# SwiGLU gate projection recast as seven block products per pair of column chunks, with up and down projections run as generators interleaved with them and PSUM banks re-divided

A Trainium2 kernel in Tile, reviewed for correctness before it was run.

## The reference

~~~python
import jax, jax.numpy as jnp
from jax import lax
import numpy as np
D_MODEL = 2048
BATCH = 1
SEQ = 256
DEPTH = 1
GRID_W = 64
PLE_DIM = 256
D_ATTN = D_MODEL // 2
D_CONV = D_MODEL - D_ATTN
N_HEADS = 8
HEAD_DIM = D_ATTN // N_HEADS
N_CONV_GROUPS = 8
CONV_W = 3
WIN_ROWS_MAX = 8
WIN_COLS = 16
D_FF = 5632
RMS_EPS = 1e-6
D_IN = 3 * D_ATTN + 3 * D_CONV
kernel_name = 'hybrid_natten_shortconv_macaron_block'
def _rmsnorm(x, g):
    x32 = x.astype(jnp.float32)
    y = x32 * lax.rsqrt(jnp.mean(x32 * x32, axis=-1, keepdims=True) + RMS_EPS)
    return (y * g.astype(jnp.float32)).astype(x.dtype)
def _group_rmsnorm(x, g, n_groups):
    b, s, c = x.shape
    xg = x.reshape(b, s, n_groups, c // n_groups).astype(jnp.float32)
    y = xg * lax.rsqrt(jnp.mean(xg * xg, axis=-1, keepdims=True) + RMS_EPS)
    return (y.reshape(b, s, c) * g.astype(jnp.float32)).astype(x.dtype)
def _swiglu(x, wg, wu, wd):
    return (jax.nn.silu(x @ wg) * (x @ wu)) @ wd
def _neighbourhood_attention(q, k, v, rpb):
    b, s, h, dh = q.shape
    rows = s // GRID_W
    kr = min(WIN_ROWS_MAX, rows)
    r = jnp.arange(rows)
    row_start = jnp.clip(r - kr // 2, 0, rows - kr)
    row_idx = row_start[:, None] + jnp.arange(kr)[None, :]
    c = jnp.arange(GRID_W)
    col_start = jnp.clip(c - WIN_COLS // 2, 0, GRID_W - WIN_COLS)
    in_win = (c[None, :] >= col_start[:, None]) & (c[None, :] < col_start[:, None] + WIN_COLS)
    qg = q.reshape(b, rows, GRID_W, h, dh)
    kg = k.reshape(b, rows, GRID_W, h, dh)[:, row_idx]
    vg = v.reshape(b, rows, GRID_W, h, dh)[:, row_idx]
    scores = jnp.einsum('brqhd,brkwhd->bhrqkw', qg, kg).astype(jnp.float32) * (dh ** -0.5)
    rel_r = row_idx - r[:, None]
    rel_c = jnp.clip(c[None, :] - c[:, None], -(WIN_COLS - 1), WIN_COLS - 1)
    bias = rpb[:, rel_r[:, None, :, None] + (WIN_ROWS_MAX - 1),
               rel_c[None, :, None, :] + (WIN_COLS - 1)]
    scores = scores + bias.astype(jnp.float32)[None]
    scores = jnp.where(in_win[:, None, :], scores, -1e30)
    probs = jax.nn.softmax(scores, axis=(-2, -1))
    out = jnp.einsum('bhrqkw,brkwhd->brqhd', probs.astype(v.dtype), vg)
    return out.reshape(b, s, h * dh)
def _short_conv(u, w, bias):
    s = u.shape[1]
    pad = CONV_W // 2
    up = jnp.pad(u, ((0, 0), (pad, CONV_W - 1 - pad), (0, 0)))
    y = up[:, 0:s] * w[0]
    for j in range(1, CONV_W):
        y = y + up[:, j:j + s] * w[j]
    return y + bias
def setup_inputs(seed: int = 0) -> dict:
    key = jax.random.key(seed)
    ks = jax.random.split(key, 24)
    f32 = jnp.float32
    def nrm(k, shape, scale):
        return jax.random.normal(k, shape, f32) * scale
    def gain(k, shape):
        return 1.0 + 0.02 * jax.random.normal(k, shape, f32)
    L, D = DEPTH, D_MODEL
    return {
        'x': nrm(ks[0], (BATCH, SEQ, D), 1.0),
        'p': nrm(ks[1], (DEPTH, BATCH, SEQ, PLE_DIM), 1.0),
        'ffn1_norm': gain(ks[2], (L, D)),
        'ffn1_wg': nrm(ks[3], (L, D, D_FF), D ** -0.5),
        'ffn1_wu': nrm(ks[4], (L, D, D_FF), D ** -0.5),
        'ffn1_wd': nrm(ks[5], (L, D_FF, D), D_FF ** -0.5),
        'mix_norm': gain(ks[6], (L, D)),
        'w_in': nrm(ks[7], (L, D, D_IN), D ** -0.5),
        'rpb': nrm(ks[8], (L, N_HEADS, 2 * WIN_ROWS_MAX - 1, 2 * WIN_COLS - 1), 0.1),
        'conv_w': nrm(ks[9], (L, CONV_W, D_CONV), CONV_W ** -0.5),
        'conv_b': nrm(ks[10], (L, D_CONV), 0.01),
        'attn_out_norm': gain(ks[11], (L, D_ATTN)),
        'conv_out_norm': gain(ks[12], (L, D_CONV)),
        'w_out': nrm(ks[13], (L, D_ATTN + D_CONV, D), (D_ATTN + D_CONV) ** -0.5),
        'ffn2_norm': gain(ks[14], (L, D)),
        'ffn2_wg': nrm(ks[15], (L, D, D_FF), D ** -0.5),
        'ffn2_wu': nrm(ks[16], (L, D, D_FF), D ** -0.5),
        'ffn2_wd': nrm(ks[17], (L, D_FF, D), D_FF ** -0.5),
        'ple_norm': gain(ks[18], (L, D)),
        'ple_w_gate': nrm(ks[19], (L, D, D), D ** -0.5),
        'ple_w_proj': nrm(ks[20], (L, PLE_DIM, D), PLE_DIM ** -0.5),
        'final_norm': gain(ks[21], (D,)),
    }
def reference(x, p, ffn1_norm, ffn1_wg, ffn1_wu, ffn1_wd, mix_norm, w_in, rpb, conv_w, conv_b,
              attn_out_norm, conv_out_norm, w_out, ffn2_norm, ffn2_wg, ffn2_wu, ffn2_wd,
              ple_norm, ple_w_gate, ple_w_proj, final_norm):
    b, s, _ = x.shape
    splits = [D_ATTN, 2 * D_ATTN, 3 * D_ATTN, 3 * D_ATTN + D_CONV, 3 * D_ATTN + 2 * D_CONV]
    h = x
    for i in range(DEPTH):
        h = h + 0.5 * _swiglu(_rmsnorm(h, ffn1_norm[i]), ffn1_wg[i], ffn1_wu[i], ffn1_wd[i])
        a = _rmsnorm(h, mix_norm[i])
        z = a @ w_in[i]
        q, k, v, gate_b, gate_c, u = jnp.split(z, splits, axis=-1)
        q = q.reshape(b, s, N_HEADS, HEAD_DIM)
        k = k.reshape(b, s, N_HEADS, HEAD_DIM)
        v = v.reshape(b, s, N_HEADS, HEAD_DIM)
        y_attn = _neighbourhood_attention(q, k, v, rpb[i])
        y_conv = gate_b * _short_conv(gate_c * u, conv_w[i], conv_b[i])
        mixed = jnp.concatenate([
            _group_rmsnorm(y_attn, attn_out_norm[i], N_HEADS),
            _group_rmsnorm(y_conv, conv_out_norm[i], N_CONV_GROUPS)], axis=-1)
        h = h + mixed @ w_out[i]
        h = h + 0.5 * _swiglu(_rmsnorm(h, ffn2_norm[i]), ffn2_wg[i], ffn2_wu[i], ffn2_wd[i])
        g = jax.nn.sigmoid(_rmsnorm(h, ple_norm[i]) @ ple_w_gate[i])
        h = h + g * (p[i] @ ple_w_proj[i])
    return _rmsnorm(h, final_norm)
_first_inputs = setup_inputs
def setup_inputs(seed=0):
    import zlib
    import numpy as np
    out = dict(_first_inputs(seed))
    spreads = {}
    factors = {'ffn1_norm': 5.02,
     'conv_b': 8.0,
     'attn_out_norm': 5.999,
     'conv_out_norm': 5.987,
     'ffn2_norm': 8.0,
     'ple_norm': 8.0,
     'final_norm': 2.763}
    for name, (base, spread) in spreads.items():
        noise = np.random.default_rng([zlib.crc32(name.encode()), seed]).standard_normal(out[name].shape)
        drawn = base * np.exp(spread * noise) if base else spread * noise
        out[name] = __import__('jax').numpy.asarray(drawn.astype(out[name].dtype))
    for name, factor in factors.items():
        out[name] = (out[name] * factor).astype(out[name].dtype)
    return out
_narrow_inputs = setup_inputs
def setup_inputs(seed=0):
    out = dict(_narrow_inputs(seed))
    wider = {'attn_out_norm': 5.97,
     'conv_out_norm': 5.98,
     'ple_norm': 12.0,
     'ple_w_gate': 3.52,
     'final_norm': 3.11}
    for name, times in wider.items():
        mean = out[name].mean()
        out[name] = (mean + times * (out[name] - mean)).astype(out[name].dtype)
    return out
_drawn_inputs = setup_inputs
def setup_inputs(seed=0):
    import zlib
    import numpy as np
    out = dict(_drawn_inputs(seed))
    spreads = {}
    factors = {}
    for name, (base, spread) in spreads.items():
        noise = np.random.default_rng([zlib.crc32(name.encode()), seed]).standard_normal(out[name].shape)
        drawn = base * np.exp(spread * noise) if base else spread * noise
        out[name] = __import__('jax').numpy.asarray(drawn.astype(out[name].dtype))
    for name, factor in factors.items():
        out[name] = (out[name] * factor).astype(out[name].dtype)
    return out
~~~

## The kernel before

This version passed the check below.

~~~python
from collections import deque
from contextlib import ExitStack
from functools import partial
import concourse.bass as bass
import concourse.tile as tile
from concourse import mybir
from concourse.masks import make_identity
from concourse._compat import with_exitstack
F32 = mybir.dt.float32
F32R = mybir.dt.float32r
BF16 = mybir.dt.bfloat16
AF = mybir.ActivationFunctionType
ALU = mybir.AluOpType
AX = mybir.AxisListType
PSUM = bass.MemoryType.PSUM
P = 128
D = 2048
DFF = 5632
KT = D // P
NC = D // 512
SEQ = 256
EPS = 1e-6
SCALE = 128.0 ** -0.5
NWARM = 9
COL = dict(ffn1=0, mix=16, ffn2=32, ple=48, attn=64, conv=72, cb=80, cw=88)
NCOL = 112
@with_exitstack
def block_kernel(ctx, tc, x, xT, pT, cols, fin, bias, mask,
                 wg1, wu1, wd1, win, wout, wg2, wu2, wd2, wpg, wpp, out):
    nc = tc.nc
    cpool = ctx.enter_context(tc.tile_pool(name="const", bufs=1))
    wpool = ctx.enter_context(tc.tile_pool(name="weights", bufs=1))
    work = ctx.enter_context(tc.tile_pool(name="work", bufs=2))
    small = ctx.enter_context(tc.tile_pool(name="small", bufs=4))
    psum = ctx.enter_context(tc.tile_pool(name="psum", bufs=4, space=PSUM))
    def act(out, in_, func=AF.Copy, **kw):
        nc.scalar.activation(out=out, in_=in_, func=func, **kw)
    stt = nc.vector.scalar_tensor_tensor
    tt = nc.vector.tensor_tensor
    def f(ap):
        return ap.bitcast(F32)
    col = cpool.tile([P, NCOL], F32, name="col")
    nc.sync.dma_start(out=col, in_=cols)
    ident = cpool.tile([P, P], F32, name="ident")
    make_identity(nc, ident)
    warm = cpool.tile([P, 1], F32, name="warm")
    nc.gpsimd.memset(warm, 1.0)
    act(warm, warm, AF.Silu)
    warm2 = work.tile([P, 512], BF16, tag="junk", name="warm2", bufs=1)
    nc.vector.memset(warm2, 0.0)
    wps = psum.tile([P, 512], F32, tag="tr", name="warm_ps")
    for i in range(NWARM):
        nc.tensor.matmul(wps, lhsT=warm2[:, 0:P], rhs=warm2, start=i == 0, stop=i == NWARM - 1)
    mhalf = cpool.tile([P, 8], F32, name="mhalf")
    nc.gpsimd.memset(mhalf, -0.5)
    h = [cpool.tile([P, D], F32, name=f"h{t}") for t in range(2)]
    aTh = [cpool.tile([P, 4, SEQ], F32R, name=f"aTh{c}") for c in range(4)]
    aTl = [cpool.tile([P, 4, SEQ], F32R, name=f"aTl{c}") for c in range(4)]
    def tr_ps(name):
        return psum.tile([P, 512], F32, tag="tr", name=name)
    def big(j, name):
        return (work.tile([P, 4, SEQ], F32R, tag=f"gh{j}", name=name + "h", bufs=1),
                work.tile([P, 4, SEQ], F32R, tag=f"gl{j}", name=name + "l", bufs=1))
    def wk(name):
        return work.tile([P, 512], F32, tag="wk", name=name, bufs=WK)
    WK = 9
    def fetch(src, name):
        raw = wpool.tile([P, 2048], F32, tag="raw", name=f"raw_{name}", bufs=4)
        nc.sync.dma_start(out=raw, in_=src)
        return raw
    def split(raw, o, name, parts=1):
        hi = wpool.tile([P, 1024], F32R, tag="whi", name=f"whi_{name}", bufs=5)
        lo = wpool.tile([P, 1024], F32R, tag="wlo", name=f"wlo_{name}", bufs=5)
        n = 1024 // parts
        for i in range(parts):
            sl = slice(i * n, (i + 1) * n)
            rsl = slice(o + i * n, o + (i + 1) * n)
            act(hi[:, sl], raw[:, rsl])
            tt(out=lo[:, sl], in0=raw[:, rsl], in1=f(hi[:, sl]), op=ALU.subtract)
        return hi, lo
    def mm3(ps, xh, xl, wh, wl, first, last):
        nc.tensor.matmul(ps, lhsT=xh, rhs=wh, start=first, stop=False)
        nc.tensor.matmul(ps, lhsT=xh, rhs=wl, start=False, stop=False)
        nc.tensor.matmul(ps, lhsT=xl, rhs=wh, start=False, stop=last)
    queue = deque()
    def pump(n=1):
        for _ in range(min(n, len(queue))):
            queue.popleft()()
    def unit(w, n, name, lhs, flush_at=None, starting=False, hook=None):
        ps = [psum.tile([P, 512], F32, tag="mm", name=f"{name}_{t}") for t in range(2)]
        ng = 4 if flush_at is not None else len(lhs)
        for g in range(ng):
            if g == flush_at:
                pump(len(queue))
            if starting:
                raw = wpool.tile([P, 2048], F32, tag="raw", name=f"raw_{name}_{g}", bufs=4)
                m = 1 if g == 0 else 2
                for i in range(0, 4, m):
                    load_xT(g, i, m)
                    isl = slice(i * 512, (i + m) * 512)
                    nc.sync.dma_start(out=raw[:, isl], in_=w[n, g][:, isl])
            else:
                raw = fetch(w[n, g], f"{name}_{g}")
                if hook is not None:
                    hook(g)
            xh, xl = lhs[g]
            for s in range(2):
                hi, lo = split(raw, s * 1024, f"{name}_{g}_{s}", 2 if starting else 1)
                for j in range(2):
                    k = s * 2 + j
                    kk = g * 4 + k
                    for t in range(2):
                        tsl = slice(t * P, (t + 1) * P)
                        mm3(ps[t], xh[:, k, tsl], xl[:, k, tsl],
                            hi[:, j * 512:(j + 1) * 512], lo[:, j * 512:(j + 1) * 512],
                            kk == 0, kk == ng * 4 - 1)
                pump()
        return ps
    aT = list(zip(aTh, aTl))
    def split_ps(ps, hi, lo):
        act(hi, ps)
        tt(out=lo, in0=ps, in1=f(hi), op=ALU.subtract)
    stats = {}
    nslot = {}
    def square_stat(which, i, t, o=None, n=512):
        if o is None:
            o = i * 512
        if (which, t) not in stats:
            stats[which, t] = small.tile([P, 5], F32, tag=f"ss{t}", name=f"ss_{which}_{t}", bufs=2)
            nslot[which, t] = 0
        nslot[which, t] += 1
        junk = work.tile([P, 512], F32, tag="junk", name=f"junk_{which}_{i}_{t}", bufs=1)
        act(junk[:, 0:n], h[t][:, o:o + n], AF.Square, accum_out=stats[which, t][:, i:i + 1])
    def rstd_of(which, only=None):
        nm = f"{which}_{only}"
        tsel = (0, 1) if only is None else (only,)
        n = len(tsel)
        s = small.tile([P, n], F32, tag="sm", name=f"sm_{nm}")
        for i, t in enumerate(tsel):
            nc.vector.tensor_reduce(out=s[:, i:i + 1], in_=stats[which, t][:, 0:nslot[which, t]],
                                    op=ALU.add, axis=AX.X)
        s2 = small.tile([P, n], F32, tag="sm2", name=f"sm2_{nm}")
        nc.vector.tensor_scalar(out=s2, in0=s, scalar1=1.0 / D, scalar2=EPS,
                                op0=ALU.mult, op1=ALU.add)
        r = small.tile([P, n], F32, tag="rstd", name=f"rstd_{nm}", bufs=4)
        nc.gpsimd.tensor_tensor(out=r, in0=s2, in1=mhalf[:, 0:n], op=ALU.pow)
        return r
    def next_aT(which, c, p):
        ps = tr_ps(f"trh_{which}_{c}_{p}")
        for kk in range(2):
            k = p * 2 + kk
            for t in range(2):
                nc.tensor.transpose(ps[:, kk * 256 + t * P:kk * 256 + (t + 1) * P],
                                    h[t][:, c * 512 + k * P:c * 512 + (k + 1) * P], ident)
        for kk in range(2):
            k = p * 2 + kk
            g = col[:, COL[which] + c * 4 + k:COL[which] + c * 4 + k + 1]
            act(aTh[c][:, k, :], ps[:, kk * 256:(kk + 1) * 256], scale=g)
            stt(out=aTl[c][:, k, :], in0=ps[:, kk * 256:(kk + 1) * 256], scalar=g,
                in1=f(aTh[c][:, k, :]), op0=ALU.mult, op1=ALU.subtract)
    def finish_chunk(which, c):
        for p in range(2):
            queue.append(partial(next_aT, which, c, p))
        for t in range(2):
            square_stat(which, c, t)
    xraw = {}
    def load_xT(c, k0, n):
        if c not in xraw:
            xraw[c] = work.tile([P, 4, SEQ], F32, tag="y", name=f"xT_{c}", bufs=2)
        raw = xraw[c]
        nc.sync.dma_start(out=raw[:, k0:k0 + n, :],
                          in_=xT[c].rearrange("p (k s) -> p k s", k=4)[:, k0:k0 + n, :])
        for k in range(k0, k0 + n):
            g = col[:, c * 4 + k:c * 4 + k + 1]
            act(aTh[c][:, k, :], raw[:, k, :], scale=g)
            stt(out=aTl[c][:, k, :], in0=raw[:, k, :], scalar=g, in1=f(aTh[c][:, k, :]),
                op0=ALU.mult, op1=ALU.subtract)
    def load_x(g):
        if g in (1, 2):
            t = g - 1
            nc.sync.dma_start(out=h[t], in_=x[t * P:(t + 1) * P, :])
            for c in range(4):
                square_stat("ffn1", c, t)
    def transpose_pair(z, p, name):
        ps = tr_ps(f"{name}_{p}")
        for kk in range(2):
            for t in range(2):
                nc.tensor.transpose(ps[:, kk * 256 + t * P:kk * 256 + (t + 1) * P],
                                    z[t][:, (p * 2 + kk) * P:(p * 2 + kk + 1) * P], ident)
        return ps.rearrange("p (k s) -> p k s", k=2)
    def pair_major(z, p, name, dst):
        hi, lo = dst
        tp = transpose_pair(z, p, name)
        split_ps(tp, hi[:, 2 * p:2 * p + 2, :], lo[:, 2 * p:2 * p + 2, :])
    def swiglu(nm, nxt, wg, wu, wd, first):
        rstd = None
        chunk = 0
        for third, cnt in enumerate((4, 4, 3)):
            gs = []
            for j in range(cnt):
                fc = chunk + j
                pg = unit(wg, fc, f"{nm}g{fc}", aT, starting=first and fc == 0)
                if first and fc == 0:
                    pu = unit(wu, fc, f"{nm}u{fc}", aT, hook=load_x)
                if rstd is None:
                    rstd = rstd_of(nm)
                sg = []
                for t in range(2):
                    s = wk(f"{nm}sg{fc}_{t}")
                    act(s, pg[t], AF.Silu, scale=rstd[:, t:t + 1])
                    sg.append(s)
                if not (first and fc == 0):
                    pu = unit(wu, fc, f"{nm}u{fc}", aT)
                gt = []
                for t in range(2):
                    g = wk(f"{nm}gt{fc}_{t}")
                    stt(out=g, in0=pu[t], scalar=rstd[:, t:t + 1], in1=sg[t],
                        op0=ALU.mult, op1=ALU.mult)
                    gt.append(g)
                dst = big(j, f"{nm}g{fc}")
                for p in range(2):
                    queue.append(partial(pair_major, gt, p, f"{nm}gT{fc}", dst))
                gs.append(dst)
            last = third == 2
            wdt = wd[:, chunk:chunk + cnt]
            chunk += cnt
            for c in range(4):
                po = unit(wdt, c, f"{nm}d{third}_{c}", gs)
                for t in range(2):
                    hs = h[t][:, c * 512:(c + 1) * 512]
                    stt(out=hs, in0=po[t], scalar=0.5, in1=hs, op0=ALU.mult, op1=ALU.add)
                if last:
                    finish_chunk(nxt, c)
    swiglu("ffn1", "mix", wg1, wu1, wd1, True)
    rstd = rstd_of("mix")
    def evict_scaled(ps, name):
        z = []
        for t in range(2):
            zt = wk(f"{name}_{t}")
            act(zt, ps[t], scale=rstd[:, t:t + 1])
            z.append(zt)
        return z
    def group_norm(y, gcol, j, slot, name):
        yn = [None, None]
        def normalise(t):
            ps = tr_ps(f"yt_{name}_{t}")
            ss = small.tile([P, 4], F32, tag="gs", name=f"gs_{name}_{t}")
            for g in range(4):
                gsl = slice(g * P, (g + 1) * P)
                nc.tensor.transpose(ps[:, gsl], y[:, g, t * P:(t + 1) * P], ident)
            junk = work.tile([P, 512], F32, tag="junk", name=f"gj_{name}_{t}", bufs=1)
            for g in range(4):
                gsl = slice(g * P, (g + 1) * P)
                act(junk[:, gsl], ps[:, gsl], AF.Square, accum_out=ss[:, g:g + 1])
            s2 = small.tile([P, 4], F32, tag="gs2", name=f"gs2_{name}_{t}")
            nc.vector.tensor_scalar(out=s2, in0=ss, scalar1=1.0 / 128, scalar2=EPS,
                                    op0=ALU.mult, op1=ALU.add)
            r = small.tile([P, 4], F32, tag="gr", name=f"gr_{name}_{t}")
            nc.gpsimd.tensor_tensor(out=r, in0=s2, in1=mhalf[:, 0:4], op=ALU.pow)
            yn[t] = wk(f"yn_{name}_{t}")
            tt(out=yn[t].rearrange("p (g c) -> p g c", g=4),
               in0=ps.rearrange("p (g c) -> p g c", g=4),
               in1=r.unsqueeze(2).broadcast_to([P, 4, P]), op=ALU.mult)
        def gained(p):
            if p == 0:
                mixed[slot] = big(j, f"m_{name}")
            mh, ml = mixed[slot]
            tp = transpose_pair(yn, p, f"yn_{name}")
            for i in range(2):
                k = p * 2 + i
                g = col[:, gcol + k:gcol + k + 1]
                act(mh[:, k, :], tp[:, i, :], scale=g)
                stt(out=ml[:, k, :], in0=tp[:, i, :], scalar=g, in1=f(mh[:, k, :]),
                    op0=ALU.mult, op1=ALU.subtract)
        def both():
            normalise(0)
            normalise(1)
        return [both, lambda: None, partial(gained, 0), partial(gained, 1)]
    msk = cpool.tile([P, 64], F32, name="msk")
    nc.sync.dma_start(out=msk, in_=mask)
    mixed = [None] * 4
    def head_major(z, j, name, dst):
        def step(p):
            if p == 0:
                dst.append(big(j, name))
            pair_major(z, p, f"{name}T", dst[0])
        queue.append(partial(step, 0))
        queue.append(partial(step, 1))
    def attention(c):
        qd, kd = [], []
        head_major(evict_scaled(unit(win, c, f"q{c}", aT), f"q{c}"), 2, f"q{c}", qd)
        head_major(evict_scaled(unit(win, 2 + c, f"k{c}", aT), f"k{c}"), 3, f"k{c}", kd)
        prob = {}
        ots = {}
        phl = {}
        y = work.tile([P, 4, SEQ], F32, tag="y", name=f"ya{c}", bufs=2)
        def scores(pr, t):
            nm = f"{c}_{pr}_{t}"
            (qh, ql), (kh, kl) = qd[0], kd[0]
            bm = work.tile([P, 512], F32, tag="bm", name=f"bm_{nm}", bufs=2)
            nc.sync.dma_start(out=bm, in_=bias[t, c * 2 + pr])
            nc.gpsimd.tensor_tensor(out=bm.rearrange("p (a b) -> p a b", b=64),
                                    in0=bm.rearrange("p (a b) -> p a b", b=64),
                                    in1=msk.unsqueeze(1).broadcast_to([P, 8, 64]),
                                    op=ALU.add)
            ps = tr_ps(f"s_{nm}")
            for i in range(2):
                hd = pr * 2 + i
                tsl = slice(t * P, (t + 1) * P)
                mm3(ps[:, i * 256:(i + 1) * 256], qh[:, hd, tsl], ql[:, hd, tsl],
                    kh[:, hd, :], kl[:, hd, :], True, True)
            s = wk(f"sc_{nm}")
            stt(out=s, in0=ps, scalar=SCALE, in1=bm, op0=ALU.mult, op1=ALU.add)
            mx = small.tile([P, 2], F32, tag="mx", name=f"mx_{nm}")
            nc.vector.tensor_reduce(out=mx, in_=s.rearrange("p (a b) -> p a b", a=2),
                                    op=ALU.max, axis=AX.X, negate=True)
            z = small.tile([P, 2], F32, tag="z", name=f"z_{nm}")
            for i in range(2):
                act(s[:, i * 256:(i + 1) * 256], s[:, i * 256:(i + 1) * 256], AF.Exp,
                    bias=mx[:, i:i + 1], accum_out=z[:, i:i + 1])
            rz = small.tile([P, 2], F32, tag="rz", name=f"rz_{nm}")
            nc.vector.reciprocal(out=rz, in_=z)
            for i in range(2):
                nc.vector.tensor_scalar_mul(s[:, i * 256:(i + 1) * 256],
                                            s[:, i * 256:(i + 1) * 256], rz[:, i:i + 1])
            prob[pr, t] = s
        def probT(hd):
            pr, i = hd // 2, hd % 2
            ps = tr_ps(f"pT_{c}_{hd}")
            for kt in range(2):
                for t in range(2):
                    nc.tensor.transpose(ps[:, kt * 256 + t * P:kt * 256 + (t + 1) * P],
                                        prob[pr, t][:, i * 256 + kt * P:i * 256 + (kt + 1) * P],
                                        ident)
            ph = work.tile([P, 512], F32R, tag="ph", name=f"ph_{c}_{hd}", bufs=2)
            pl = work.tile([P, 512], F32R, tag="pl", name=f"pl_{c}_{hd}", bufs=2)
            split_ps(ps, ph, pl)
            phl[hd] = ph, pl
        def attend(hd):
            pr, i = hd // 2, hd % 2
            if i == 0:
                ots[pr] = tr_ps(f"ot_{c}_{pr}")
            ot = ots[pr]
            ph, pl = phl[hd]
            for kt in range(2):
                ksl = slice(kt * 256, (kt + 1) * 256)
                hsl = slice(hd * P, (hd + 1) * P)
                mm3(ot[:, i * 256:(i + 1) * 256], vh[:, kt, hsl], vl[:, kt, hsl],
                    ph[:, ksl], pl[:, ksl], kt == 0, kt == 1)
            if i == 1:
                act(y[:, 2 * pr:2 * pr + 2, :], ot.rearrange("p (k s) -> p k s", k=2))
        queue.extend(partial(scores, pr, t) for pr in range(2) for t in range(2))
        pv = unit(win, 4 + c, f"v{c}", aT)
        vh = work.tile([P, 2, 512], F32R, tag="vh", name=f"vh{c}", bufs=1)
        vl = work.tile([P, 2, 512], F32R, tag="vl", name=f"vl{c}", bufs=1)
        for t in range(2):
            act(vh[:, t, :], pv[t], scale=rstd[:, t:t + 1])
            stt(out=vl[:, t, :], in0=pv[t], scalar=rstd[:, t:t + 1], in1=f(vh[:, t, :]),
                op0=ALU.mult, op1=ALU.subtract)
        queue.append(partial(probT, 0))
        for hd in range(3):
            queue.append(partial(probT, hd + 1))
            queue.append(partial(attend, hd))
        queue.append(partial(attend, 3))
        queue.extend(group_norm(y, COL["attn"] + c * 4, c, c, f"a{c}"))
    def conv(c):
        zc = evict_scaled(unit(win, 8 + c, f"c{c}", aT), f"c{c}")
        pu = unit(win, 10 + c, f"u{c}", aT)
        for t in range(2):
            stt(out=zc[t], in0=pu[t], scalar=rstd[:, t:t + 1], in1=zc[t],
                op0=ALU.mult, op1=ALU.mult)
        y = work.tile([P, 4, SEQ], F32, tag="y", name=f"yc{c}", bufs=2)
        def w(j, g):
            o = COL["cw"] + j * 8 + c * 4 + g
            return col[:, o:o + 1]
        def taps(p):
            tp = transpose_pair(zc, p, f"cu{c}")
            for i in range(2):
                g = p * 2 + i
                act(y[:, g, :], tp[:, i, :], AF.Identity, scale=w(1, g),
                    bias=col[:, COL["cb"] + c * 4 + g:COL["cb"] + c * 4 + g + 1])
                stt(out=y[:, g, 1:], in0=tp[:, i, 0:SEQ - 1], scalar=w(0, g), in1=y[:, g, 1:],
                    op0=ALU.mult, op1=ALU.add)
                stt(out=y[:, g, 0:SEQ - 1], in0=tp[:, i, 1:], scalar=w(2, g),
                    in1=y[:, g, 0:SEQ - 1], op0=ALU.mult, op1=ALU.add)
        def gate(p):
            tp = transpose_pair(zb, p, f"zb{c}")
            tt(out=y[:, 2 * p:2 * p + 2, :], in0=tp, in1=y[:, 2 * p:2 * p + 2, :], op=ALU.mult)
        queue.extend(partial(taps, p) for p in range(2))
        zb = evict_scaled(unit(win, 6 + c, f"b{c}", aT), f"b{c}")
        queue.append(lambda: (gate(0), gate(1)))
        queue.extend(group_norm(y, COL["conv"] + c * 4, 2 + c, 2 + c, f"c{c}"))
    attention(0)
    attention(1)
    conv(0)
    conv(1)
    for c in range(4):
        po = unit(wout, c, f"o{c}", mixed, flush_at=3 if c == 0 else 4)
        for t in range(2):
            hs = h[t][:, c * 512:(c + 1) * 512]
            tt(out=hs, in0=po[t], in1=hs, op=ALU.add)
        finish_chunk("ffn2", c)
    swiglu("ffn2", "ple", wg2, wu2, wd2, False)
    rstd = rstd_of("ple")
    praw = wk("praw").rearrange("p (k s) -> p k s", k=2)
    nc.sync.dma_start(out=praw, in_=pT.rearrange("p (k s) -> p k s", k=2))
    pTh = work.tile([P, 512], F32R, tag="ph", name="pTh", bufs=2).rearrange("p (k s) -> p k s", k=2)
    pTl = work.tile([P, 512], F32R, tag="pl", name="pTl", bufs=2).rearrange("p (k s) -> p k s", k=2)
    act(pTh, praw)
    tt(out=pTl, in0=praw, in1=f(pTh), op=ALU.subtract)
    gfin = [work.tile([P, 1024], F32, tag=f"gl{i}", name=f"gfin{i}", bufs=1) for i in range(2)]
    for i in range(2):
        nc.sync.dma_start(out=gfin[i], in_=fin[i].broadcast_to([P, 1024]))
    hgt = [work.tile([P, 1024], F32, tag=f"gh{i}", name=f"hg{i}", bufs=1) for i in range(4)]
    hg = [[hgt[t * 2 + c // 2][:, (c % 2) * 512:(c % 2 + 1) * 512] for c in range(4)]
          for t in range(2)]
    def ple_sig(t, i, n, pgate):
        s = wk(f"sig{i}_{t}")[:, 0:n]
        act(s, pgate, AF.Sigmoid, scale=rstd[:, t:t + 1])
        return s
    def ple_add(t, i, o, n, s, proj):
        tt(out=s, in0=s, in1=proj, op=ALU.mult)
        hs = h[t][:, o:o + n]
        tt(out=hs, in0=hs, in1=s, op=ALU.add)
        square_stat("fin", i, t, o, n)
    for c in range(4):
        if c % 2 == 0:
            raw = fetch(wpp[c // 2], f"pp{c}")
        hi, lo = split(raw, (c % 2) * 1024, f"pp{c}")
        pp = [psum.tile([P, 512], F32, tag="tr", name=f"pp{c}_{t}") for t in range(2)]
        for j in range(2):
            for t in range(2):
                tsl = slice(t * P, (t + 1) * P)
                mm3(pp[t], pTh[:, j, tsl], pTl[:, j, tsl], hi[:, j * 512:(j + 1) * 512],
                    lo[:, j * 512:(j + 1) * 512], j == 0, j == 1)
        pr = []
        for t in range(2):
            w_ = wk(f"prj{c}_{t}")
            act(w_, pp[t])
            pr.append(w_)
        if c < 3:
            pg = unit(wpg, c, f"pg{c}", aT)
            for t in range(2):
                ple_add(t, c, c * 512, 512, ple_sig(t, c, 512, pg[t]), pr[t])
                nc.gpsimd.tensor_tensor(out=hg[t][c], in0=h[t][:, c * 512:(c + 1) * 512],
                                        in1=gfin[c // 2][:, (c % 2) * 512:(c % 2 + 1) * 512],
                                        op=ALU.mult)
    pg = [psum.tile([P, 512], F32, tag="mm", name=f"pg3_{t}") for t in range(2)]
    pgb = tr_ps("pg3_b")
    late = []
    for g in range(4):
        raw = fetch(wpg[3, g], f"pg3_{g}")
        xh, xl = aT[g]
        for s in range(2):
            hi, lo = split(raw, s * 1024, f"pg3_{g}_{s}")
            for j in range(2):
                k = s * 2 + j
                ops = (xh[:, k], xl[:, k], hi[:, j * 512:(j + 1) * 512],
                       lo[:, j * 512:(j + 1) * 512], g * 4 + k)
                late.append(ops)
        if g == 1:
            for t in range(2):
                for a, b, c_, d, kk in late:
                    tsl = slice(t * P, (t + 1) * P)
                    if t == 0:
                        mm3(pg[0], a[:, tsl], b[:, tsl], c_, d, kk == 0, False)
                    else:
                        mm3(pg[1][:, 0:256], a[:, tsl], b[:, tsl], c_[:, 0:256], d[:, 0:256],
                            kk == 0, False)
                        mm3(pgb[:, 0:256], a[:, tsl], b[:, tsl], c_[:, 256:], d[:, 256:],
                            kk == 0, False)
            late = []
    for a, b, c_, d, kk in late:
        mm3(pg[0], a[:, 0:P], b[:, 0:P], c_, d, False, kk == 15)
    for o, dst in ((0, pg[1]), (256, pgb)):
        for a, b, c_, d, kk in late:
            mm3(dst[:, 0:256], a[:, P:], b[:, P:], c_[:, o:o + 256], d[:, o:o + 256],
                False, kk == 15)
    def finish(t):
        r = rstd_of("fin", t)
        for c in range(3):
            if c == 1:
                nc.vector.tensor_scalar_mul(hg[t][c], hg[t][c], r)
            else:
                act(hg[t][c], hg[t][c], scale=r)
            nc.sync.dma_start(out=out[t * P:(t + 1) * P, c * 512:(c + 1) * 512], in_=hg[t][c])
        stt(out=hg[t][3], in0=h[t][:, 1536:], scalar=r, in1=gfin[1][:, 512:],
            op0=ALU.mult, op1=ALU.mult)
        nc.sync.dma_start(out=out[t * P:(t + 1) * P, 1536:], in_=hg[t][3])
    ple_add(0, 3, 1536, 512, ple_sig(0, 3, 512, pg[0]), pr[0])
    sa = ple_sig(1, 3, 256, pg[1][:, 0:256])
    sb = ple_sig(1, 4, 256, pgb[:, 0:256])
    ple_add(1, 3, 1536, 256, sa, pr[1][:, 0:256])
    ple_add(1, 4, 1792, 256, sb, pr[1][:, 256:])
    finish(0)
    finish(1)
def kernel(x, p, ffn1_norm, ffn1_wg, ffn1_wu, ffn1_wd, mix_norm, w_in, rpb, conv_w, conv_b,
           attn_out_norm, conv_out_norm, w_out, ffn2_norm, ffn2_wg, ffn2_wu, ffn2_wd,
           ple_norm, ple_w_gate, ple_w_proj, final_norm):
    import numpy as np
    import concourse.bacc as bacc
    from concourse.bass_utils import run_bass_kernel_spmd
    def tiles(w):
        w = np.asarray(w)[0]
        k, n = w.shape
        return np.ascontiguousarray(
            w.reshape(k // 512, 4, P, n // 512, 512).transpose(3, 0, 2, 1, 4)
        ).reshape(n // 512, k // 512, P, 2048)
    def kmajor(a):
        a = np.asarray(a)
        c = a.shape[1] // 512
        return np.ascontiguousarray(
            a.T.reshape(c, 4, P, SEQ).transpose(0, 2, 1, 3)).reshape(c, P, 4 * SEQ)
    def colv(v):
        return np.asarray(v).reshape(-1, P).T
    x2 = np.asarray(x)[0]
    p2 = np.asarray(p)[0, 0]
    cols = np.ascontiguousarray(np.concatenate(
        [colv(ffn1_norm[0]), colv(mix_norm[0]), colv(ffn2_norm[0]), colv(ple_norm[0]),
         colv(attn_out_norm[0]), colv(conv_out_norm[0]), colv(conv_b[0]),
         colv(conv_w[0][0]), colv(conv_w[0][1]), colv(conv_w[0][2])], axis=1))
    s = np.arange(SEQ)
    row, cc = s // 64, s % 64
    rr = row[None, :] - row[:, None] + 7
    rc = np.clip(cc[None, :] - cc[:, None], -15, 15) + 15
    tab = np.asarray(rpb)[0][:, rr, rc]
    tab = np.ascontiguousarray(
        tab.reshape(4, 2, 2, P, SEQ).transpose(2, 0, 3, 1, 4)).reshape(2, 4, P, 512)
    c64 = np.arange(64)
    st = np.clip(c64 - 8, 0, 48)
    inwin = (c64[None, :] >= st[:, None]) & (c64[None, :] < st[:, None] + 16)
    msk = np.where(inwin, np.float32(0.0), np.float32(-1e30)).astype(np.float32)
    msk = np.ascontiguousarray(np.concatenate([msk, msk], axis=0))
    pw = np.ascontiguousarray(
        np.asarray(ple_w_proj)[0].reshape(2, P, 2, 2, 512).transpose(2, 1, 3, 0, 4)
    ).reshape(2, P, 2048)
    arrays = {
        "x": np.ascontiguousarray(x2),
        "xT": kmajor(x2),
        "pT": np.ascontiguousarray(p2.T.reshape(2, P, SEQ).transpose(1, 0, 2)).reshape(P, 512),
        "cols": cols,
        "fin": np.ascontiguousarray(np.asarray(final_norm).reshape(2, 1, 1024)),
        "bias": tab,
        "mask": msk,
        "wg1": tiles(ffn1_wg), "wu1": tiles(ffn1_wu), "wd1": tiles(ffn1_wd),
        "win": tiles(w_in), "wout": tiles(w_out),
        "wg2": tiles(ffn2_wg), "wu2": tiles(ffn2_wu), "wd2": tiles(ffn2_wd),
        "wpg": tiles(ple_w_gate), "wpp": pw,
    }
    nc = bacc.Bacc("TRN2", target_bir_lowering=False, num_devices=1)
    args = [nc.dram_tensor(f"in_{n}", a.shape, mybir.dt.from_np(a.dtype),
                           kind="ExternalInput").ap() for n, a in arrays.items()]
    args.append(nc.dram_tensor("out_0", (SEQ, D), F32, kind="ExternalOutput").ap())
    with tile.TileContext(nc) as tc:
        block_kernel(tc, *args)
    r = run_bass_kernel_spmd(nc, [{f"in_{n}": a for n, a in arrays.items()}], core_ids=[0])
    return r.results[0]["out_0"].reshape(1, SEQ, D)
~~~

## The change

The gate matmul of both feed-forward blocks is the target. Column chunk 0 keeps the ordinary path, and the other ten chunks are taken in five pairs. Each pair is computed as a 2x2x2 block product with seven block multiplies instead of eight, over two row tiles, even and odd K blocks, and two column halves. `unit` becomes a generator, `pieces`, so that the up and down projections of one period interleave with the gate products of the next pair. PSUM is split into four two-bank tags, `mm`, `tr`, `pa` and `pb`.

~~~diff
--- before.py
+++ after.py
@@ -25,15 +25,15 @@
 COL = dict(ffn1=0, mix=16, ffn2=32, ple=48, attn=64, conv=72, cb=80, cw=88)
 NCOL = 112
 @with_exitstack
 def block_kernel(ctx, tc, x, xT, pT, cols, fin, bias, mask,
-                 wg1, wu1, wd1, win, wout, wg2, wu2, wd2, wpg, wpp, out):
+                 wg1, ws1, wu1, wd1, win, wout, wg2, ws2, wu2, wd2, wpg, wpp, out):
     nc = tc.nc
     cpool = ctx.enter_context(tc.tile_pool(name="const", bufs=1))
     wpool = ctx.enter_context(tc.tile_pool(name="weights", bufs=1))
     work = ctx.enter_context(tc.tile_pool(name="work", bufs=2))
     small = ctx.enter_context(tc.tile_pool(name="small", bufs=4))
-    psum = ctx.enter_context(tc.tile_pool(name="psum", bufs=4, space=PSUM))
+    psum = ctx.enter_context(tc.tile_pool(name="psum", bufs=2, space=PSUM))
     def act(out, in_, func=AF.Copy, **kw):
         nc.scalar.activation(out=out, in_=in_, func=func, **kw)
     stt = nc.vector.scalar_tensor_tensor
     tt = nc.vector.tensor_tensor
@@ -55,16 +55,23 @@
     nc.gpsimd.memset(mhalf, -0.5)
     h = [cpool.tile([P, D], F32, name=f"h{t}") for t in range(2)]
     aTh = [cpool.tile([P, 4, SEQ], F32R, name=f"aTh{c}") for c in range(4)]
     aTl = [cpool.tile([P, 4, SEQ], F32R, name=f"aTl{c}") for c in range(4)]
+    banks = dict(wide=True, unit=0, tr=0)
     def tr_ps(name):
-        return psum.tile([P, 512], F32, tag="tr", name=name)
+        banks["tr"] += 1
+        tag = "pb" if banks["wide"] and banks["tr"] % 2 else "tr"
+        return psum.tile([P, 512], F32, tag=tag, name=name)
+    def unit_ps(name):
+        banks["unit"] += 1
+        tag = "pa" if banks["wide"] and banks["unit"] % 2 else "mm"
+        return [psum.tile([P, 512], F32, tag=tag, name=f"{name}_{t}") for t in range(2)]
     def big(j, name):
         return (work.tile([P, 4, SEQ], F32R, tag=f"gh{j}", name=name + "h", bufs=1),
                 work.tile([P, 4, SEQ], F32R, tag=f"gl{j}", name=name + "l", bufs=1))
     def wk(name):
         return work.tile([P, 512], F32, tag="wk", name=name, bufs=WK)
-    WK = 9
+    WK = 10
     def fetch(src, name):
         raw = wpool.tile([P, 2048], F32, tag="raw", name=f"raw_{name}", bufs=4)
         nc.sync.dma_start(out=raw, in_=src)
         return raw
@@ -85,10 +92,10 @@
     queue = deque()
     def pump(n=1):
         for _ in range(min(n, len(queue))):
             queue.popleft()()
-    def unit(w, n, name, lhs, flush_at=None, starting=False, hook=None):
-        ps = [psum.tile([P, 512], F32, tag="mm", name=f"{name}_{t}") for t in range(2)]
+    def pieces(w, n, name, lhs, flush_at=None, starting=False, hook=None):
+        ps = unit_ps(name)
         ng = 4 if flush_at is not None else len(lhs)
         for g in range(ng):
             if g == flush_at:
                 pump(len(queue))
@@ -114,9 +121,17 @@
                         mm3(ps[t], xh[:, k, tsl], xl[:, k, tsl],
                             hi[:, j * 512:(j + 1) * 512], lo[:, j * 512:(j + 1) * 512],
                             kk == 0, kk == ng * 4 - 1)
                 pump()
+                yield
         return ps
+    def unit(*a, **kw):
+        g = pieces(*a, **kw)
+        while True:
+            try:
+                next(g)
+            except StopIteration as e:
+                return e.value
     aT = list(zip(aTh, aTl))
     def split_ps(ps, hi, lo):
         act(hi, ps)
         tt(out=lo, in0=ps, in1=f(hi), op=ALU.subtract)
@@ -191,48 +206,182 @@
     def pair_major(z, p, name, dst):
         hi, lo = dst
         tp = transpose_pair(z, p, name)
         split_ps(tp, hi[:, 2 * p:2 * p + 2, :], lo[:, 2 * p:2 * p + 2, :])
-    def swiglu(nm, nxt, wg, wu, wd, first):
-        rstd = None
-        chunk = 0
-        for third, cnt in enumerate((4, 4, 3)):
-            gs = []
-            for j in range(cnt):
-                fc = chunk + j
-                pg = unit(wg, fc, f"{nm}g{fc}", aT, starting=first and fc == 0)
-                if first and fc == 0:
-                    pu = unit(wu, fc, f"{nm}u{fc}", aT, hook=load_x)
-                if rstd is None:
-                    rstd = rstd_of(nm)
-                sg = []
+    SF = []
+    def factors(nm, c):
+        if c == 0:
+            del SF[:]
+        tags = (("gh2", "gl2"), ("gh3", "gl3"), ("vh", "vl"), ("y", "y"))[c]
+        sh, sl = [work.tile([P, 4, 2, P], F32R, tag=tags[i], name=f"{nm}s{'hl'[i]}{c}",
+                            bufs=2 if tags[i] == "y" else 1) for i in range(2)]
+        SF.append((sh, sl))
+        tmp = wpool.tile([P, 2048], F32, tag="raw", name=f"{nm}sraw{c}", bufs=4)
+        a = tmp[:, 0:1024]
+        tt(out=a, in0=f(aTh[c].rearrange("p k s -> p (k s)")),
+           in1=f(aTl[c].rearrange("p k s -> p (k s)")), op=ALU.add)
+        a = a.rearrange("p (k e t s) -> p k e t s", k=2, e=2, t=2)
+        v = tmp[:, 1024:].rearrange("p (i k s) -> p i k s", i=4, k=2)
+        tt(out=v[:, 0], in0=a[:, :, 0, 1], in1=a[:, :, 1, 1], op=ALU.subtract)
+        tt(out=v[:, 2], in0=a[:, :, 0, 1], in1=a[:, :, 0, 0], op=ALU.subtract)
+        tt(out=v[:, 1], in0=a[:, :, 1, 1], in1=v[:, 2], op=ALU.subtract)
+        tt(out=v[:, 3], in0=a[:, :, 1, 0], in1=v[:, 1], op=ALU.subtract)
+        act(sh, v)
+        tt(out=sl, in0=v, in1=f(sh), op=ALU.subtract)
+    def aux(i, k):
+        c, j = k // 2, k % 2
+        return SF[c][0][:, i - 1, j, :], SF[c][1][:, i - 1, j, :]
+    def quad(r, o, k):
+        c, j = k // 2, (k % 2) * 2 + o
+        return aTh[c][:, j, r * P:(r + 1) * P], aTl[c][:, j, r * P:(r + 1) * P]
+    class Pair:
+        def __init__(self, nm, w, i, rstd):
+            self.nm, self.w, self.i, self.rstd = f"{nm}s{i}", w, i, rstd
+            self.raws = {}
+        def prep(self, n):
+            tags = (n,) if n < 8 else (8 + 2 * (n - 8), 9 + 2 * (n - 8))
+            for m in tags:
+                raw = wpool.tile([P, 2048], F32, tag="raw", name=f"raw_{self.nm}_{m}", bufs=4)
+                src = self.w[self.i, m % 8]
+                sl = [raw[:, j * 512:(j + 1) * 512] for j in range(4)]
+                if m < 8:
+                    nc.sync.dma_start(out=raw, in_=src)
+                    tt(out=sl[0], in0=sl[0], in1=sl[3], op=ALU.add)
+                    tt(out=sl[2], in0=sl[0], in1=sl[2], op=ALU.add)
+                    tt(out=sl[3], in0=sl[2], in1=sl[1], op=ALU.add)
+                else:
+                    nc.sync.dma_start(out=sl[0], in_=src[:, 0:512])
+                    nc.sync.dma_start(out=raw[:, 1024:], in_=src[:, 1024:])
+                    tt(out=sl[0], in0=sl[0], in1=sl[2], op=ALU.add)
+                self.raws[m] = raw
+        def mm(self, q, x, w, k):
+            xh, xl = x
+            mm3(self.q[q], xh, xl, w[0], w[1], k == 0, k == 7)
+        def step(self, n):
+            if n < 8:
+                if n == 0:
+                    self.q = {q: psum.tile([P, 512], F32, tag=tag, name=f"{self.nm}q{q}")
+                              for q, tag in ((7, "pa"), (2, "pa"), (6, "pb"), (4, "pb"))}
+                raw = self.raws.pop(n)
+                u = [split(raw, h_ * 1024, f"{self.nm}_{n}_{h_}") for h_ in range(2)]
+                for q, x, h_, j in ((7, aux(3, n), 0, 0), (2, quad(0, 1, n), 0, 1),
+                                    (6, aux(2, n), 1, 0), (4, quad(1, 1, n), 1, 1)):
+                    self.mm(q, x, [z[:, j * 512:(j + 1) * 512] for z in u[h_]], n)
+                return
+            if n == 8:
+                self.q = {q: psum.tile([P, 512], F32, tag=tag, name=f"{self.nm}q{q}")
+                          for q, tag in ((1, "pa"), (5, "pa"), (3, "pb"))}
+            k0 = 2 * (n - 8)
+            ra, rb = self.raws.pop(8 + k0), self.raws.pop(9 + k0)
+            th = wpool.tile([P, 1024], F32R, tag="whi", name=f"whi_{self.nm}_{n}t", bufs=5)
+            tl = wpool.tile([P, 1024], F32R, tag="wlo", name=f"wlo_{self.nm}_{n}t", bufs=5)
+            us = []
+            for d, r in enumerate((ra, rb)):
+                us.append(split(r, 1024, f"{self.nm}_{n}_{d}"))
+                sl = slice(d * 512, (d + 1) * 512)
+                act(th[:, sl], r[:, 0:512])
+                tt(out=tl[:, sl], in0=r[:, 0:512], in1=f(th[:, sl]), op=ALU.subtract)
+            for d in range(2):
+                k = k0 + d
+                u = [[z[:, j * 512:(j + 1) * 512] for z in us[d]] for j in range(2)]
+                sl = slice(d * 512, (d + 1) * 512)
+                self.mm(1, quad(0, 0, k), u[0], k)
+                self.mm(3, aux(4, k), u[1], k)
+                self.mm(5, aux(1, k), (th[:, sl], tl[:, sl]), k)
+        def half(self):
+            q = self.q
+            self.c = [wk(f"{self.nm}c{i}") for i in range(4)]
+            c11, c12, c21, c22 = self.c
+            act(c12, q[6])
+            act(c11, q[2])
+            tt(out=c22, in0=q[7], in1=c12, op=ALU.add)
+            tt(out=c21, in0=q[4], in1=c22, op=ALU.subtract)
+        def whole(self):
+            q = self.q
+            c11, c12, c21, c22 = self.c
+            x = wk(f"{self.nm}x")
+            act(x, q[1])
+            tt(out=c11, in0=c11, in1=x, op=ALU.add)
+            tt(out=c21, in0=c21, in1=x, op=ALU.add)
+            tt(out=x, in0=q[5], in1=x, op=ALU.subtract)
+            tt(out=c22, in0=c22, in1=x, op=ALU.add)
+            tt(out=c12, in0=c12, in1=x, op=ALU.add)
+            tt(out=c12, in0=q[3], in1=c12, op=ALU.add)
+            for i, z in enumerate(self.c):
+                act(z, z, AF.Silu, scale=self.rstd[:, i // 2:i // 2 + 1])
+    def swiglu(nm, nxt, wg, ws, wu, wd, first):
+        pend = []
+        gate = {}
+        def combine(u, pr, sched):
+            banks["wide"] = pr is None
+            if pr is None:
+                while pend:
+                    pend.pop()()
+                for _ in u:
+                    pass
+                return
+            pr.prep(0)
+            for n, cnt in enumerate(sched):
+                for i in range(cnt):
+                    next(u, None)
+                    while pend:
+                        pend.pop()()
+                pr.step(n)
+                if n + 1 < len(sched):
+                    pr.prep(n + 1)
+                if n == 7:
+                    pend.append(pr.half)
+                if n == 11:
+                    pend.append(pr.whole)
+            for _ in u:
+                assert False
+        def up(fc, g, j):
+            pu = yield from pieces(wu, fc, f"{nm}u{fc}", aT,
+                                   hook=load_x if first and fc == 0 else None)
+            if fc == 0:
+                gate["rstd"] = rstd_of(nm)
                 for t in range(2):
-                    s = wk(f"{nm}sg{fc}_{t}")
-                    act(s, pg[t], AF.Silu, scale=rstd[:, t:t + 1])
-                    sg.append(s)
-                if not (first and fc == 0):
-                    pu = unit(wu, fc, f"{nm}u{fc}", aT)
-                gt = []
-                for t in range(2):
-                    g = wk(f"{nm}gt{fc}_{t}")
-                    stt(out=g, in0=pu[t], scalar=rstd[:, t:t + 1], in1=sg[t],
-                        op0=ALU.mult, op1=ALU.mult)
-                    gt.append(g)
-                dst = big(j, f"{nm}g{fc}")
-                for p in range(2):
-                    queue.append(partial(pair_major, gt, p, f"{nm}gT{fc}", dst))
-                gs.append(dst)
-            last = third == 2
-            wdt = wd[:, chunk:chunk + cnt]
-            chunk += cnt
+                    act(g[t], gate["pg"][t], AF.Silu, scale=gate["rstd"][:, t:t + 1])
+            for t in range(2):
+                stt(out=g[t], in0=pu[t], scalar=gate["rstd"][:, t:t + 1], in1=g[t],
+                    op0=ALU.mult, op1=ALU.mult)
+            dst = big(j, f"{nm}g{fc}")
+            for p in range(2):
+                queue.append(partial(pair_major, g, p, f"{nm}gT{fc}", dst))
+            return dst
+        def down(c0, gs, last):
             for c in range(4):
-                po = unit(wdt, c, f"{nm}d{third}_{c}", gs)
+                po = yield from pieces(wd[:, c0:c0 + len(gs)], c, f"{nm}d{c0}_{c}", gs)
                 for t in range(2):
                     hs = h[t][:, c * 512:(c + 1) * 512]
                     stt(out=hs, in0=po[t], scalar=0.5, in1=hs, op0=ALU.mult, op1=ALU.add)
                 if last:
                     finish_chunk(nxt, c)
-    swiglu("ffn1", "mix", wg1, wu1, wd1, True)
+        def opening():
+            g = [wk(f"{nm}sg0_{t}") for t in range(2)]
+            dst = yield from up(0, g, 0)
+            yield from down(0, [dst], False)
+        def period(i, pr):
+            gs = []
+            for j in range(2):
+                gs.append((yield from up(1 + 2 * i + j, [pr.c[j], pr.c[2 + j]], j)))
+            yield from down(1 + 2 * i, gs, i == 4)
+        banks["wide"] = True
+        gate["pg"] = unit(wg, 0, f"{nm}g0", aT, starting=first)
+        banks["wide"] = False
+        u = opening()
+        for c in range(4):
+            next(u)
+            factors(nm, c)
+        pr = Pair(nm, ws, 0, None)
+        combine(u, pr, [1] * 12)
+        pr.rstd = gate["rstd"]
+        for i in range(5):
+            nx = Pair(nm, ws, i + 1, gate["rstd"]) if i < 4 else None
+            combine(period(i, pr), nx, [2] * 8 + [4] * 4)
+            pr = nx
+        banks["wide"] = True
+    swiglu("ffn1", "mix", wg1, ws1, wu1, wd1, True)
     rstd = rstd_of("mix")
     def evict_scaled(ps, name):
         z = []
         for t in range(2):
@@ -399,9 +548,9 @@
         for t in range(2):
             hs = h[t][:, c * 512:(c + 1) * 512]
             tt(out=hs, in0=po[t], in1=hs, op=ALU.add)
         finish_chunk("ffn2", c)
-    swiglu("ffn2", "ple", wg2, wu2, wd2, False)
+    swiglu("ffn2", "ple", wg2, ws2, wu2, wd2, False)
     rstd = rstd_of("ple")
     praw = wk("praw").rearrange("p (k s) -> p k s", k=2)
     nc.sync.dma_start(out=praw, in_=pT.rearrange("p (k s) -> p k s", k=2))
     pTh = work.tile([P, 512], F32R, tag="ph", name="pTh", bufs=2).rearrange("p (k s) -> p k s", k=2)
@@ -426,9 +575,9 @@
     for c in range(4):
         if c % 2 == 0:
             raw = fetch(wpp[c // 2], f"pp{c}")
         hi, lo = split(raw, (c % 2) * 1024, f"pp{c}")
-        pp = [psum.tile([P, 512], F32, tag="tr", name=f"pp{c}_{t}") for t in range(2)]
+        pp = [tr_ps(f"pp{c}_{t}") for t in range(2)]
         for j in range(2):
             for t in range(2):
                 tsl = slice(t * P, (t + 1) * P)
                 mm3(pp[t], pTh[:, j, tsl], pTl[:, j, tsl], hi[:, j * 512:(j + 1) * 512],
@@ -444,9 +593,9 @@
                 ple_add(t, c, c * 512, 512, ple_sig(t, c, 512, pg[t]), pr[t])
                 nc.gpsimd.tensor_tensor(out=hg[t][c], in0=h[t][:, c * 512:(c + 1) * 512],
                                         in1=gfin[c // 2][:, (c % 2) * 512:(c % 2 + 1) * 512],
                                         op=ALU.mult)
-    pg = [psum.tile([P, 512], F32, tag="mm", name=f"pg3_{t}") for t in range(2)]
+    pg = unit_ps("pg3")
     pgb = tr_ps("pg3_b")
     late = []
     for g in range(4):
         raw = fetch(wpg[3, g], f"pg3_{g}")
@@ -505,8 +654,13 @@
         k, n = w.shape
         return np.ascontiguousarray(
             w.reshape(k // 512, 4, P, n // 512, 512).transpose(3, 0, 2, 1, 4)
         ).reshape(n // 512, k // 512, P, 2048)
+    def quads(w):
+        w = np.asarray(w)[0][:, 512:]
+        return np.ascontiguousarray(
+            w.reshape(8, 2, P, 5, 2, 512)[:, (0, 1, 0, 1), :, :, (1, 0, 0, 1)]
+            .transpose(3, 1, 2, 0, 4)).reshape(5, 8, P, 2048)
     def kmajor(a):
         a = np.asarray(a)
         c = a.shape[1] // 512
         return np.ascontiguousarray(
@@ -541,11 +695,11 @@
         "cols": cols,
         "fin": np.ascontiguousarray(np.asarray(final_norm).reshape(2, 1, 1024)),
         "bias": tab,
         "mask": msk,
-        "wg1": tiles(ffn1_wg), "wu1": tiles(ffn1_wu), "wd1": tiles(ffn1_wd),
+        "wg1": tiles(ffn1_wg[:, :, :512]), "ws1": quads(ffn1_wg), "wu1": tiles(ffn1_wu), "wd1": tiles(ffn1_wd),
         "win": tiles(w_in), "wout": tiles(w_out),
-        "wg2": tiles(ffn2_wg), "wu2": tiles(ffn2_wu), "wd2": tiles(ffn2_wd),
+        "wg2": tiles(ffn2_wg[:, :, :512]), "ws2": quads(ffn2_wg), "wu2": tiles(ffn2_wu), "wd2": tiles(ffn2_wd),
         "wpg": tiles(ple_w_gate), "wpp": pw,
     }
     nc = bacc.Bacc("TRN2", target_bir_lowering=False, num_devices=1)
     args = [nc.dram_tensor(f"in_{n}", a.shape, mybir.dt.from_np(a.dtype),
~~~

## The check

The check is the build for the chip, then a run in the instruction-level simulator with its race detector on. The run must end, and the outputs must be finite and agree with the reference within bounds. The ways it can end:

A. it passes
B. a data race: two accesses to the same memory (SBUF, PSUM or DRAM) that nothing orders, a PSUM bank conflict among them
C. a semaphore race: a wait that different increments can meet, or an increment or clear that is not ordered with a wait and can change what the wait sees
D. deadlock or hang: instructions wait on each other for ever, whether the build finds the cycle, the simulator stops, or the run times out
E. NaN or inf turns up in an output or on the way
F. wrong values: finite, but they differ from the reference by more than the check allows
G. a read of memory that was never written or still holds another tile's data, or an access out of bounds
H. the build refuses the kernel: no space, an operand or instruction that the hardware rules do not allow, or a check of the builder such as low-precision accumulation
I. the chip stops the program with an error

## The review, before the run

**Algebra, safe.** `quads` has two separated index tuples, so the length-4 axis moves to the front. `transpose(3, 1, 2, 0, 4)` then gives slots B12, B21, B11, B22. The products are:
- P7=(A21−A11)(B12+B22) and P2=A12·B21.
- P6=(A22−A21+A11)(B11+B12+B22) and P4=A22(B11+B12+B21+B22).
- P1=A11·B11, P5=(A21−A22)(B11+B12) and P3=(A12−A22+A21−A11)B22.

`half` and `whole` give C11=P1+P2, C12=P6+P5−P1+P3, C21=P4−P7−P6+P1 and C22=P7+P6+P5−P1. All four expand correctly. The added rounding is small beside the hi/lo three-pass scheme.

**Trip counts, safe.** Opening yields 8+8=16, met by 4+12. A period yields 16+16=32, met by `[2] * 8 + [4] * 4`. `half` runs before `step(8)` replaces `self.q`. `whole` runs after `pr.rstd` is set and before the next pair's `step(0)`.

**Space, safe.** PSUM is 4 tags × 2 = 8 banks. SBUF comes to about 209,400 bytes per partition with `WK = 10`, under the usable 208 KiB that the Trainium skill's "SBUF — State Buffer" page gives. `factors` borrows slots of equal size (4096 bytes).

**Slots.** At program-order points, `raw` peaks at 3 of 4, `whi` and `wlo` at 4 of 5, and `wk` at about 6 of 10. The tight one is `pa`. Gate chunk 0 holds both slots (unit 1 in ffn1, unit 53 in ffn2, both odd). Its Silu is written only after `up(0)`, while `step(0)` already wants `pa`. That Silu needs only `rstd_of(nm)` and free `wk` slots, nothing behind `step(0)`, so reordering can free the banks. This is uncomfortable but not a cycle.

**PSUM operands, safe.** Every `tt` in `half` and `whole` has at most one PSUM input. Each q tile owns a bank, with start at k=0 and stop at k=7.

**Queue against consumers, the least trusted place.** `up` does not transpose the gated activations. It creates `dst = big(j, ...)` and only queues `partial(pair_major, g, p, ...)` twice. The writes to `dst` happen when `pump()` runs, and `pieces` pumps once after each half-group's matmuls.

- Old thirds (4, 4, 3 chunks): the last chunk's two transposes were pumped during group 0 and read at group 2 or 3. Safe.
- `period`: `gs` has two entries. Chunk j=0 is pumped during the second `up`. Chunk j=1 is pumped after the two halves of down group 0 and read at group 1. Safe.
- `opening`: `yield from down(0, [dst], False)` passes one entry, so `ng = len(lhs)` is 1 and group 0 reads the tile just queued.

Tracing the ninth `next(u)`: `up(0)` queues p=0 and p=1, then `down` enters `pieces`. `flush_at` is None, so nothing is flushed. `xh, xl = lhs[g]` is `dst`, and the s=0 matmuls read `xh[:, 0]` and `xh[:, 1]`. Only then does `pump()` run `pair_major` p=0, which writes those blocks. The s=1 matmuls read blocks 2 and 3 before the second pump writes them. Neither `combine` nor `Pair.step` pumps.

For down chunk c=0, all four K blocks of `dst`, hi and lo, are therefore read before any write in program order. Automatic dependencies make this a write-after-read and so preserve the wrong order. In ffn1 this is the first use of tags `gh0` and `gl0`, so the bytes have never been written. In ffn2 the same slots previously held `mixed[0]`.

Because a tile takes its slot at its first write, the builder might instead report a cycle: the read lacks a slot and the write waits on the read. The root is a read of an unwritten tile.

A fix is to drain the queue before `down` in `opening`.

Chances: A 3%, B 1%, C 1%, D 16%, E 9%, F 3%, G 59%, H 7%, I 1%.

Forecast: G.

## The result

The version read memory that it had not written, or went out of bounds.

~~~text
RuntimeError: Attempt to read data for sbuf tensor ffn1g0h_630 (id: 113) accessed memory that's uninitialized
~~~

## The repair

A later version passed the same check. Against the failing version:

~~~diff
--- before.py
+++ after.py
@@ -359,6 +359,9 @@
         def opening():
             g = [wk(f"{nm}sg0_{t}") for t in range(2)]
             dst = yield from up(0, g, 0)
+            yield
+            pump(len(queue))
+            yield
             yield from down(0, [dst], False)
         def period(i, pr):
             gs = []
@@ -373,7 +376,7 @@
             next(u)
             factors(nm, c)
         pr = Pair(nm, ws, 0, None)
-        combine(u, pr, [1] * 12)
+        combine(u, pr, [1] * 8 + [2, 1, 1, 2])
         pr.rstd = gate["rstd"]
         for i in range(5):
             nx = Pair(nm, ws, i + 1, gate["rstd"]) if i < 4 else None
~~~

## Which parts matter

Each of these was run through the same check:

- only the part of the repair at lines 362 to 362 (from `yield from down(0, [dst], False)`) of the failing version: was refused by the build ("AssertionError:  /   line 712, in kernel: block_kernel(tc, *args) /   line 386, in block_kernel: swiglu("ffn1", "mix", wg1, ws1, wu1, wd1, True)")
- only the part of the repair at lines 376 to 376 (from `combine(u, pr, [1] * 12)`) of the failing version: read memory that it had not written, or went out of bounds, as before

## Why

**The fault.** The read comes before the write in program order, in `opening`:

- `dst = yield from up(0, g, 0)`
- `yield from down(0, [dst], False)`

`up` returns a tile pair that it has not filled. It runs `dst = big(j, f"{nm}g{fc}")` and then only queues the two halves with `queue.append(partial(pair_major, g, p, f"{nm}gT{fc}", dst))`. The transposes and splits that write `dst` are emitted later, when `pump()` pops them. Inside `pieces`, `pump()` stands after the matmuls of each half-group.

**Order of events.** Four `next(u)` calls run beside `factors`. In `combine`, trips n=0 to 3 take the fifth to eighth. These first eight calls reach the eight yields of `up`. The ninth, on trip n=4, resumes past the last yield of `up`.

1. It finishes the gating and queues p=0 and p=1.
2. It enters `down` for c=0, where `flush_at` is None, so nothing is drained. `len(lhs)` is 1, so group 0 is `dst` itself.
3. At s=0 the matmuls read blocks 0 and 1 of `dst`.
4. Only then does `pump()` emit `pair_major` for p=0, which writes those blocks.
5. The tenth `next(u)` repeats this with blocks 2 and 3, before p=1 is pumped.

The first operand that `mm3` takes in its first matmul is `lhsT=xh`, the hi tile. Its name is built as `"ffn1" + "g0" + "h"`, which matches `ffn1g0h_630` in the message. In `ffn1` nothing has used tag `gh0` before this point.

**Why the old code and `period` escape it.** The old down projection had three or four chunks in `lhs`. The last chunk's two queue entries were pumped during group 0 and read two or three groups later. `period` has two chunks, so the second is pumped during group 0 and read in group 1. Only the one-chunk list is read in the same group that pumps it.

**The repair.** The curing line is `pump(len(queue))` before `down`. It emits both `pair_major` calls, so all four K blocks of hi and lo are written ahead of the first matmul that reads them, and the automatic dependency becomes write before read. That changes the order itself, so it is a cure. The repaired version also agrees with the reference.

The two added `yield` lines let products of the first pair be emitted between the gating, the transposes and the down matmuls. By reading, they are not needed for correctness. They raise the generator's yields from 16 to 18. Four are consumed before `combine`, so 14 remain, and `[1] * 8 + [2, 1, 1, 2]` sums to 14.

**What the parts show.**

- With only the lines in `opening`, the schedule asks for 12 of the 14. The loop `for _ in u: assert False` then finds another yield. That fits the AssertionError raised under `swiglu`, although the printed trace does not show the inner frame.
- With only the new schedule, the extra calls are absorbed by `next(u, None)` and the read fails as before.

So the schedule line cures nothing. It pays for the two yields.

A smaller repair would be `pump(len(queue))` alone before `down`, with `[1] * 12` kept: not run.

**Not settled.** The message does not say which matmul was refused, or what the same early read would have done in `ffn2`, which the failing run did not reach. No run separates the pump from the yields.

## On a chip

By the code, yes: the c=0 down matmuls would consume whatever bytes lie there, so the contribution of chunk 0 to `h[t][:, 0:512]` would be wrong, in `ffn2` as well as `ffn1`. This rests on the program order in the code. It was not run on a chip, and nothing shown says what unwritten SBUF holds there.

## The review in hindsight

The review named the cause and the letter. The deciding step was to follow the queue entries through the generator rather than stop at the data flow of `dst`: "For down chunk c=0, all four K blocks of `dst`, hi and lo, are therefore read before any write in program order." It got there by comparing the `lhs` lists of the old thirds, `period` and `opening`, and by counting to the ninth `next(u)`.

Its proposed fix, draining the queue before `down`, is the curing line of the repair. It kept 16% for a deadlock or hang, and named as one way there a build cycle, because a tile takes its slot at first write. The result shows no such report.

Of the places it cleared, the algebra, the PSUM bank split, the buffer counts and the SBUF total are left unchanged by the repair, and the repaired version passes with them. The trip counts it cleared held for the failing version, where the assertion did not fire; the repair changes them to match its two yields.

## What to carry to other kernels

When producers are deferred in a queue and emitted by a pump inside the consumer's loop, count how many pumps run before the first read of each deferred tile, against the queue entries up to and including its writers, for every length of the operand list. A list shortened to one entry can remove the distance that made the old order safe. Automatic dependencies follow program order, so they do not turn a read emitted too early into a wait for its writer. If a fix adds yields to a generator driven by a fixed schedule, change the schedule's sum with it.
